# A change to a kernel

A Trainium2 kernel in Tile. Each change is traced through the code before it is run; then its result is given, and at the end why.

## The inputs

From the reference program:

~~~python
D_MODEL = 2048
BATCH = 1
SEQ = 256
DEPTH = 2
DEC_BATCH = 8
DEC_SEQ = 1
PAST_LEN = 1024
PAGE_SIZE = 128
MIX_WIDTH = D_MODEL
N_MEM = 256
MEM_HEADS = 4
MEM_HD = 128
MEM_Q_DIM = MEM_HEADS * MEM_HD
WINDOW = 128
SWA_HD = 64
SWA_Q_HEADS = (MIX_WIDTH - MEM_Q_DIM) // SWA_HD
SWA_KV_HEADS = 4
SWA_GROUP = SWA_Q_HEADS // SWA_KV_HEADS
SWA_Q_DIM = SWA_Q_HEADS * SWA_HD
SWA_KV_DIM = SWA_KV_HEADS * SWA_HD
N_BUCKETS = 32
MAX_DISTANCE = WINDOW
HG_DK = 128
HG_DV = 128
HG_HEADS = (MIX_WIDTH - MEM_Q_DIM) // HG_DV
HG_K_DIM = HG_HEADS * HG_DK
HG_V_DIM = HG_HEADS * HG_DV
HG_CHUNK = 64
N_SWA_LAYERS = (DEPTH + 1) // 2
N_HG_LAYERS = DEPTH // 2
SWA_SPLITS = (SWA_Q_DIM, SWA_KV_DIM, SWA_KV_DIM, MEM_Q_DIM, MIX_WIDTH)
HG_SPLITS = (HG_K_DIM, HG_K_DIM, HG_V_DIM, MEM_Q_DIM, MIX_WIDTH)
DEEPNORM_ALPHA = (2.0 * DEPTH) ** 0.25
DEEPNORM_BETA = (8.0 * DEPTH) ** -0.25
LN_EPS = 1e-5
RMS_EPS = 1e-6
kernel_name = 'swa_sink_hgrn2_memxattn_hybrid_step'
def setup_inputs(seed: int = 0) -> dict:
    key = jax.random.key(seed)
    ks = jax.random.split(key, 20)
    def nrm(k, shape, scale=1.0):
        return jax.random.normal(k, shape, jnp.float32) * scale
    win_buf = min(WINDOW, PAST_LEN)
    d_in = D_MODEL ** -0.5
    return {
        'x_prompt': nrm(ks[0], (BATCH, SEQ, D_MODEL)),
        'x_sample': nrm(ks[1], (DEC_BATCH, DEC_SEQ, D_MODEL)),
        'cache_mem_k': nrm(ks[2], (DEPTH, DEC_BATCH, N_MEM, MEM_HEADS, MEM_HD)),
        'cache_mem_v': nrm(ks[3], (DEPTH, DEC_BATCH, N_MEM, MEM_HEADS, MEM_HD)),
        'cache_swa_k': nrm(ks[4], (N_SWA_LAYERS, DEC_BATCH, win_buf, SWA_KV_HEADS, SWA_HD)),
        'cache_swa_v': nrm(ks[5], (N_SWA_LAYERS, DEC_BATCH, win_buf, SWA_KV_HEADS, SWA_HD)),
        'state_hgrn': nrm(ks[6], (N_HG_LAYERS, DEC_BATCH, HG_HEADS, HG_DK, HG_DV), 0.5),
        'mem_prompt': nrm(ks[7], (BATCH, N_MEM, D_MODEL)),
        'rel_bias': nrm(ks[8], (N_BUCKETS, SWA_Q_HEADS), 0.5),
        'swa_w_in': nrm(ks[9], (N_SWA_LAYERS, D_MODEL, sum(SWA_SPLITS)), d_in),
        'swa_sinks': nrm(ks[10], (N_SWA_LAYERS, SWA_Q_HEADS), 0.5),
        'hg_w_in': nrm(ks[11], (N_HG_LAYERS, D_MODEL, sum(HG_SPLITS)), d_in),
        'hg_lb_logits': nrm(ks[12], (DEPTH, HG_K_DIM)),
        'hg_norm_w': 1.0 + nrm(ks[13], (N_HG_LAYERS, HG_V_DIM), 0.02),
        'w_mem_k': nrm(ks[14], (DEPTH, D_MODEL, MEM_Q_DIM), d_in),
        'w_mem_v': nrm(ks[15], (DEPTH, D_MODEL, MEM_Q_DIM), d_in),
        'w_out': nrm(ks[16], (DEPTH, MIX_WIDTH, D_MODEL), DEEPNORM_BETA * MIX_WIDTH ** -0.5),
        'ln_w': 1.0 + nrm(ks[17], (DEPTH, D_MODEL), 0.02),
        'ln_b': nrm(ks[18], (DEPTH, D_MODEL), 0.02),
    }
def setup_inputs(seed=0):
    import zlib
    import numpy as np
    out = dict(_drawn_inputs(seed))
    spreads = {}
    factors = {'cache_mem_k': 4.951,
     'cache_mem_v': 3.771,
     'rel_bias': 3.549,
     'swa_sinks': 8.0,
     'hg_norm_w': 8.0}
    for name, (base, spread) in spreads.items():
        noise = np.random.default_rng([zlib.crc32(name.encode()), seed]).standard_normal(out[name].shape)
        drawn = base * np.exp(spread * noise) if base else spread * noise
        out[name] = jnp.asarray(drawn.astype(out[name].dtype))
    for name, factor in factors.items():
        out[name] = (out[name] * factor).astype(out[name].dtype)
    return out
~~~

## The kernel

This version passes the check below. Parts that the changes do not touch are left out, as marked.

~~~python
import math
from collections import deque
from contextlib import ExitStack
import numpy as np
import concourse.bass as bass
import concourse.tile as tile
from concourse import mybir
from concourse._compat import with_exitstack
F32 = mybir.dt.float32
F16 = mybir.dt.float16
I32 = mybir.dt.int32
AF = mybir.ActivationFunctionType
ALU = mybir.AluOpType
AX = mybir.AxisListType
P = 128
NC = 16
TP = 256
TS = 8
T = TP + TS
NQ = 12
LROW = P * 287 + 32
NM = 4
HD = 12
SW = 1024.0
SA = 8.0
SP = 1024.0
CP = 1.0 / (SW * SA)
CSWA = 0.125 / (SA * SA)
CMEM = (128.0 ** -0.5) / (SA * SA)
MASKED = -1.0e30
ALPHA = 4.0 ** 0.25
LN_EPS = 1e-5
RMS_EPS = 1e-6
LEVELS = (1, 2, 4, 8, 16, 32, 64)
NMASK = len(LEVELS) * 64
SM_LB = 0
SM_NORM = SM_LB + 2 * HD
SM_LNW = SM_NORM + HD
SM_LNB = SM_LNW + 2 * NC
SM_SINK = SM_LNB + 2 * NC
SM_N = SM_SINK + 26
class Stream:
    def __init__(self, nc, pool, nraw, nsplit):
        self.nc, self.pool = nc, pool
        self.nraw, self.nsplit = nraw, nsplit
        self.units = []
        self.raw = {}
        self.hl = {}
    def add(self, src, fn, scale=SW, pre=None, split=True):
        self.units.append((src, fn, scale, pre, split))
    def parts(self, i):
        n = 4 if i == 0 else 1
        w = 2048 // n
        return [slice(k * w, (k + 1) * w) for k in range(n)]
    def load(self, i):
        t = self.pool.tile([P, 2048], F32, tag="raw", name=f"raw{i}", bufs=self.nraw)
        for k, s in enumerate(self.parts(i)):
            self.nc.sync.dma_start(t[:, s], self.units[i][0][:, s])
            if i == 0:
                self.after_load(k)
        self.raw[i] = t
    def prep(self, i):
        _, _, scale, pre, split = self.units[i]
        raw = self.raw[i]
        if pre is not None:
            pre(raw)
        if not split:
            self.hl[i] = raw
            return
        hl = self.pool.tile([P, 2, 2048], F16, tag="hl", name=f"hl{i}", bufs=self.nsplit)
        for k, s in enumerate(self.parts(i)):
            if i == 0:
                self.before_split(k)
            self.nc.scalar.activation(hl[:, 0, s], raw[:, s], AF.Copy, scale=scale)
            self.nc.vector.scalar_tensor_tensor(
                hl[:, 1, s], raw[:, s], scale, hl[:, 0, s], op0=ALU.mult, op1=ALU.subtract
            )
        self.hl[i] = hl
    def run(self, pump):
        n = len(self.units)
        loaded = prepped = 0
        free = 0
        def loads():
            nonlocal loaded
            while loaded < n and loaded < free + self.nraw:
                self.load(loaded)
                loaded += 1
        loads()
        for i in range(n):
            while prepped < n and prepped < i + self.nsplit:
                self.prep(prepped)
                if self.units[prepped][4] and free == prepped:
                    free += 1
                prepped += 1
                loads()
            self.units[i][1](self.hl.pop(i))
            del self.raw[i]
            while free < prepped and (free <= i or self.units[free][4]):
                free += 1
            loads()
            pump(i)
@with_exitstack
def trunk_kernel(
    ctx: ExitStack,
    tc: tile.TileContext,
    xT: bass.AP,
    memT: bass.AP,
    w_in0: bass.AP,
    w_in1: bass.AP,
    w_mk: bass.AP,
    w_mv: bass.AP,
    w_o: bass.AP,
    c_mk: bass.AP,
    c_mv: bass.AP,
    c_sk: bass.AP,
    c_sv: bass.AP,
    state: bass.AP,
    small: bass.AP,
# ... lines 119 to 122 left out
    sel_d: bass.AP,
    y_o: bass.AP,
    mk_o: bass.AP,
    mv_o: bass.AP,
# ... lines 127 to 131 left out
    ss_o: bass.AP,
    dbg=None,
):
    nc = tc.nc
    mm = nc.tensor.matmul
    cp = ctx.enter_context(tc.tile_pool(name="cp", bufs=1))
    ps = ctx.enter_context(tc.tile_pool(name="ps", bufs=1, space=bass.MemoryType.PSUM))
    dp = ctx.enter_context(tc.tile_pool(name="dp", bufs=1, space=bass.MemoryType.DRAM))
    def bank(tag, bufs, name):
        return ps.tile([P, 512], F32, tag=tag, name=name, bufs=bufs)
    stream = Stream(nc, cp, 3, 3)
    xres = cp.tile([P, NC, T], F32, name="xres")
    small_t = cp.tile([P, SM_N], F32, name="small_t")
    nc.gpsimd.dma_start(small_t, small)
    ident = cp.tile([P, P], F32, name="ident")
    nc.gpsimd.dma_start(ident, ident_d)
    ident16 = cp.tile([P, P], F16, name="ident16")
    l0 = ExitStack()
    pm = l0.enter_context(tc.tile_pool(name="pm", bufs=1))
    rel_t = pm.tile([33, 24], F32, name="rel_t")
    nc.gpsimd.memset(rel_t[32:33], MASKED)
    nc.gpsimd.dma_start(rel_t[0:32], relb)
    oneh_t = pm.tile([33, 383 + P], F32, name="oneh_t")
    nc.scalar.dma_start(oneh_t, onehot_d)
    sinks_t = small_t[: TS * NQ, SM_SINK + 24 :]
    ones_ln = cp.tile([P, P], F32, name="ones_ln")
    nc.vector.memset(ones_ln, 1.0 / 2048.0)
    ones_rms = cp.tile([P, P], F32, name="ones_rms")
    nc.vector.memset(ones_rms, 1.0 / 128.0)
    eps_rms = cp.tile([P, 1], F32, name="eps_rms")
    nc.vector.memset(eps_rms, RMS_EPS)
    nsink = cp.tile([P, 24], F32, name="nsink")
    nsinks = pm.tile([TS * NQ, 2], F32, name="nsinks")
    lb = cp.tile([P, HD], F32, name="lb")
    hl_lb = cp.tile([P, 3, HD], F32, name="hl_lb")
    lbw = cp.tile([P, 4, HD], F32, name="lbw")
    l_t = pm.tile([24, 383], F32, name="l_t")
    l_d = dp.tile([24, LROW], F32, name="l_d")[:, :]
    bias_s = pm.tile([P, 2, NQ], F32, name="bias_s")
    def small_work():
        nc.vector.tensor_copy(ident16, ident)
        nc.vector.tensor_scalar_mul(nsink, small_t[:, SM_SINK : SM_SINK + 24], -1.0)
        nc.vector.tensor_scalar_mul(nsinks, sinks_t, -1.0)
        lg = small_t[:, SM_LB : SM_LB + 2 * HD].rearrange("p (l h) -> p l h", l=2)
        nc.vector.tensor_tensor(lbw[:, 0], lg[:, 0], lg[:, 1], op=ALU.max)
        for l in range(2):
            nc.vector.tensor_tensor(lbw[:, 1 + l], lg[:, l], lbw[:, 0], op=ALU.subtract)
        nc.scalar.activation(lbw[:, 1:3], lbw[:, 1:3], AF.Exp)
        nc.vector.tensor_tensor(lbw[:, 3], lbw[:, 1], lbw[:, 2], op=ALU.add)
        nc.vector.reciprocal(lbw[:, 0], lbw[:, 3])
        nc.vector.tensor_tensor(lbw[:, 1], lbw[:, 1], lbw[:, 0], op=ALU.mult)
        nc.vector.tensor_tensor(lbw[:, 2], lbw[:, 2], lbw[:, 0], op=ALU.mult)
        nc.vector.tensor_tensor(lbw[:, 3], lbw[:, 1], lbw[:, 2], op=ALU.add)
        nc.vector.tensor_tensor(lb, lbw[:, 3], lbw[:, 1], op=ALU.subtract)
        nc.vector.tensor_scalar(hl_lb[:, 0], lb, -0.5, 0.5, op0=ALU.mult, op1=ALU.add)
        nc.vector.tensor_scalar(hl_lb[:, 1], lb, 0.5, -0.5, op0=ALU.mult, op1=ALU.add)
        nc.vector.tensor_tensor(hl_lb[:, 2], lb, hl_lb[:, 0], op=ALU.add)
        lps = bank("sc", 2, "lps")
        mm(lps[:24, :383], rel_t, oneh_t[:, :383], start=True, stop=True)
        nc.vector.tensor_copy(l_t, lps[:24, :383])
        bps = bank("sc", 2, "bps")
        mm(bps[:, :24], oneh_t[:32, 383:], rel_t[:32], start=True, stop=True)
        nc.vector.tensor_copy(bias_s, bps[:, :24].rearrange("p (j a) -> p a j", a=2))
    def split_from(dst_hi, dst_lo, src, scale):
        nc.scalar.activation(dst_hi, src, AF.Copy, scale=scale)
        nc.vector.scalar_tensor_tensor(dst_lo, src, scale, dst_hi, op0=ALU.mult, op1=ALU.subtract)
    xhl = cp.tile([P, 2, NC, T], F16, name="xhl")
    mhl = pm.tile([P, 2, NC, TP], F16, name="mhl")
    mix = cp.tile([P, NC, T], F32, name="mix")
    bhl = cp.tile([P, 2, NC, T], F16, name="bhl")
    mqhl = cp.tile([P, 2, NM, T], F16, name="mqhl")
    mkhl = cp.tile([P, 2, NM, TP], F16, name="mkhl")
    mvhl = cp.tile([P, 2, 2, 512], F16, name="mvhl")
    def load_x(k):
        nc.sync.dma_start(xres[:, 4 * k : 4 * k + 4], xT[:, 4 * k : 4 * k + 4])
    def split_x(k):
        c = slice(4 * k, 4 * k + 4)
        split_from(xhl[:, 0, c], xhl[:, 1, c], xres[:, c], SA)
    stream.after_load, stream.before_split = load_x, split_x
    side = deque()
    def pump(n):
        for _ in range(n):
            while side:
                try:
                    next(side[0])
                    break
                except StopIteration:
                    side.popleft()
            if not side:
                return
    def drain():
        while side:
            for _ in side.popleft():
                pass
    def passes(out, lhs, rhs, start, stop):
        mm(out, lhs(0), rhs(0), start=start, stop=False)
        mm(out, lhs(0), rhs(1), start=False, stop=False)
        mm(out, lhs(1), rhs(0), start=False, stop=stop)
    def proj(hl, src, n, name):
        w = hl.rearrange("p s (c f) -> p s c f", c=NC)
        pt = bank("pj", 2, name)
        for c in range(NC):
            passes(pt[:, :n], lambda s: w[:, s, c], lambda s: src[:, s, c], c == 0, c == NC - 1)
        return pt[:, :n]
    p0 = l0.enter_context(tc.tile_pool(name="p0", bufs=1))
    qhl = p0.tile([P, 2, NQ, T], F16, name="qhl")
    kf = p0.tile([P, 2, T], F32, name="kf")
    khl = p0.tile([P, 2, 2, T], F16, name="khl")
    vf = p0.tile([P, 2, T], F32, name="vf")
    vhl = p0.tile([P, 2, 2, 256], F16, name="vhl")
    vsn = p0.tile([TS, 256], F32, name="vsn")
    tbias = {}
    def spread_bias(g):
        dst = bass.AP(tensor=l_d.tensor, offset=l_d.offset + g * 32 * 287, ap=[[LROW, 24], [288, 32], [1, 287]])
        src = l_t[:, 96 - 32 * g : 383 - 32 * g].unsqueeze(1).to_broadcast([24, 32, 287])
        nc.gpsimd.dma_start(dst, src)
    def load_bias(j):
        if j < NQ and j not in tbias:
            t = p0.tile([P, 2, 256], F32, tag="tb", name=f"tb{j}", bufs=2)
            src = bass.AP(tensor=l_d.tensor, offset=l_d.offset + 2 * j * LROW + 31, ap=[[287, P], [LROW, 2], [1, 256]])
            nc.sync.dma_start(t, src)
            tbias[j] = t
    def k_unit(p):
        def fn(hl):
            pt = proj(hl, xhl, T, f"k{p}")
            nc.scalar.activation(kf[:, p], pt, AF.Copy, scale=CP)
            split_from(khl[:, 0, p], khl[:, 1, p], pt, 1.0 / SW)
            if p == 1:
                nc.gpsimd.dma_start(kp_o, kf[:, :, P:TP])
        return fn
    def v_unit(p):
        def fn(hl):
            pt = proj(hl, xhl, T, f"v{p}")
            nc.scalar.activation(vf[:, p], pt, AF.Copy, scale=CP)
            if p == 1:
                nc.gpsimd.dma_start(vp_o, vf[:, :, P:TP])
            v_rows(p)
        return fn
    def v_rows(p):
        f = slice(p * P, (p + 1) * P)
        pt = bank("pt", 2, f"vt{p}")
        for n in range(2):
            nc.tensor.transpose(pt[:, n * P : (n + 1) * P], vf[:, p, n * P : (n + 1) * P], ident)
        nc.tensor.transpose(pt[:TS, 256:384], vf[:, p, TP:T], ident)
        src = pt[:, :256].rearrange("p (n f) -> p n f", n=2)
        split_from(vhl[:, 0, :, f], vhl[:, 1, :, f], src, SA)
        nc.vector.tensor_copy(vsn[:, f], pt[:TS, 256:384])
    def q_unit(j):
        def fn(hl):
            load_bias(j)
            load_bias(j + 1)
            pt = proj(hl, xhl, T, f"q{j}")
            split_from(qhl[:, 0, j], qhl[:, 1, j], pt, 1.0 / SW)
            side.append(swa_side(j))
        return fn
    def swa_side(j):
        pr = j // 6
        tb = tbias.pop(j)
        s = p0.tile([P, 2, 384], F32, tag="s", name=f"s{j}", bufs=2)
        nm = p0.tile([P, 2, 2], F32, tag="nm", name=f"nm{j}", bufs=2)
        z = p0.tile([P, 2, 2], F32, tag="z", name=f"z{j}", bufs=2)
        es = p0.tile([P, 2, 2], F32, tag="es", name=f"es{j}", bufs=2)
        seg = ((slice(0, P), slice(P, 256)), (slice(P, 384), slice(0, 256)))
        sc = [bank("sc", 2, f"sc{j}_{a}") for a in range(2)]
        for n in range(2):
            for a in range(2):
                r = slice(64 * a, 64 * a + 64)
                keys = slice(0, P) if n == 0 else slice(0, 256)
                passes(
                    sc[a][:, seg[n][0]],
                    lambda h: qhl[r, h, j, n * P : (n + 1) * P],
                    lambda h: khl[r, h, pr, keys],
                    True,
                    True,
                )
        for a in range(2):
# ... lines 308 to 337 left out
        for a in range(2):
            phl[a] = p0.tile([P, 2, 384], F16, tag="phl", name=f"phl{j}_{a}", bufs=2)
# ... lines 340 to 358 left out
    pss = {}
    def sk_pre(raw):
        v = raw.rearrange("p (r b k) -> p r b k", r=2, b=TS)
        nc.vector.tensor_copy(v[:, :, :, 0], kf[:, :, TP:T])
        nc.gpsimd.dma_start(ks_o, raw)
    def sk_unit(hl):
# ... lines 365 to 378 left out
        st = p0.tile([P, 2, TS, NQ], F32, name="st_s")
# ... lines 380 to 386 left out
        R = TS * NQ
# ... lines 388 to 390 left out
        rows = p0.tile([R, 2, P], F32, name="rows_sb")
        nm = p0.tile([R, 2], F32, name="nm_s")
        z = p0.tile([R, 2], F32, name="z_s")
        es = p0.tile([R, 2], F32, name="es_s")
# ... lines 395 to 408 left out
        phl = p0.tile([P, 2, 2, R], F16, name="phl_s")
        src = pb[:, : 2 * R].rearrange("p (a r) -> p a r", a=2)
        split_from(phl[:, 0], phl[:, 1], src, SP)
        pss["p"] = phl
    def sv_pre(raw):
        v = raw.rearrange("p (b f) -> p b f", b=TS)
        for b in range(TS):
            nc.gpsimd.dma_start(v[0:1, b], vsn[b : b + 1])
        nc.gpsimd.dma_start(vs_o, raw)
    def sv_unit(hl):
        v = hl.rearrange("p s (b f) -> p s b f", b=TS)
        phl = pss["p"]
# ... lines 421 to 437 left out
    def mq_unit(h):
        def fn(hl):
            pt = proj(hl, xhl, T, f"mq{h}")
            split_from(mqhl[:, 0, h], mqhl[:, 1, h], pt, 1.0 / SW)
        return fn
    def mk_unit(l, h):
        def fn(hl):
            pt = proj(hl, mhl, TP, f"mk{l}{h}")
            f = cp.tile([P, TP], F32, tag="ms", name=f"mkf{l}{h}", bufs=2)
            nc.scalar.activation(f, pt, AF.Copy, scale=CP)
            nc.gpsimd.dma_start(mk_o[l, :, h], f)
            split_from(mkhl[:, 0, h], mkhl[:, 1, h], pt, 1.0 / SW)
        return fn
    mvp = {}
    def mv_unit(l, t):
        def fn(hl):
            w = hl.rearrange("p s (c f) -> p s c f", c=4)
            if t == 0:
                mvp[l] = [bank("pj", 2, f"mv{l}{m}") for m in range(2)]
            for m in range(2):
                for c in range(4):
                    cc = 4 * t + c
                    ms = slice(m * P, (m + 1) * P)
                    out = mvp[l][m]
                    mm(out, mhl[:, 0, cc, ms], w[:, 0, c], start=cc == 0, stop=False)
                    mm(out, mhl[:, 0, cc, ms], w[:, 1, c], start=False, stop=False)
                    mm(out, mhl[:, 1, cc, ms], w[:, 0, c], start=False, stop=cc == NC - 1)
            if t == 3:
                for m in range(2):
                    f = cp.tile([P, 512], F32, tag="ms", name=f"mvf{l}{m}", bufs=2)
                    nc.scalar.activation(f, mvp[l][m], AF.Copy, scale=CP)
                    nc.gpsimd.dma_start(mv_o[l, :, m], f)
                    split_from(mvhl[:, 0, m], mvhl[:, 1, m], mvp[l][m], 1.0 / SW)
        return fn
    def memp_side(l, h):
        sc = bank("sc", 2, f"msc{l}{h}")
        s = cp.tile([P, 2, TP], F32, tag="ms", name=f"ms{l}{h}", bufs=2)
        nm = cp.tile([P, 2], F32, tag="mnm", name=f"mnm{l}{h}", bufs=2)
        z = cp.tile([P, 2], F32, tag="mz", name=f"mz{l}{h}", bufs=2)
# ... lines 477 to 487 left out
        pt = bank("pt", 2, f"mpt{l}{h}")
# ... lines 489 to 491 left out
        phl = cp.tile([P, 2, 512], F16, tag="mphl", name=f"mphl{l}{h}", bufs=2)
# ... lines 493 to 506 left out
    def ck_unit(l, t):
        def fn(hl):
            v = hl.rearrange("p s (b h m) -> p s b h m", b=2, h=NM)
            if t == 0:
                mst["s"] = bank("ms", 1, f"mss{l}")
            sv = mst["s"][:, :128].rearrange("p (m r s) -> p m r s", m=2, s=2)
            for bb in range(2):
                b = 2 * t + bb
                for h in range(NM):
                    for m in range(2):
                        r = b * NM + h
                        ms = slice(m * P, (m + 1) * P)
                        mm(sv[:, m, r], v[:, 0, bb, h, ms], mqhl[:, :, h, TP + b], start=True, stop=False)
                        mm(sv[:, m, r, 0:1], v[:, 1, bb, h, ms], mqhl[:, 0, h, TP + b : TP + b + 1], start=False, stop=True)
            if t == 3:
                mems_soft(l)
        return fn
    def mems_soft(l):
        R = TS * NM
        sv = mst["s"][:, :128].rearrange("p (r s) -> p r s", s=2)
        st = cp.tile([P, 2 * R], F32, tag="mst", name=f"mst{l}")
# ... lines 528 to 531 left out
        rows = cp.tile([R, TP], F32, tag="mrows", name=f"mrows{l}")
        nm = cp.tile([R, 1], F32, tag="mrnm", name=f"mrnm{l}")
        z = cp.tile([R, 1], F32, tag="mrz", name=f"mrz{l}")
        nc.vector.tensor_reduce(nm, pr[:R, :TP], axis=AX.X, op=ALU.max, negate=True)
        nc.vector.tensor_scalar_mul(nm, nm, CMEM)
        nc.scalar.activation(rows, pr[:R, :TP], AF.Exp, bias=nm, scale=CMEM, accum_out=z)
        nc.vector.reciprocal(z, z)
        nc.vector.tensor_scalar_mul(rows, rows, z)
# ... lines 540 to 542 left out
        phl = cp.tile([P, 2 * R, 2], F16, tag="msphl", name=f"msphl{l}")
        split_from(phl[:, :, 0], phl[:, :, 1], pb[:, : 2 * R], SP)
        mst["p"] = phl
    def cv_unit(l, t):
        def fn(hl):
            v = hl.rearrange("p s (b m f) -> p s b m f", b=2, m=2)
            R = TS * NM
            phl = mst["p"].rearrange("p (m r) s -> p m r s", m=2)
            if t == 0:
                mst["o"] = bank("ms", 1, f"mso{l}")
            ov = mst["o"][:, :64].rearrange("p (h b s) -> p h b s", h=NM, s=2)
            for bb in range(2):
                b = 2 * t + bb
                for h in range(NM):
                    r = b * NM + h
                    f = slice(h * P, (h + 1) * P)
                    for m in range(2):
                        mm(ov[:, h, b], v[:, 0, bb, m, f], phl[:, m, r], start=m == 0, stop=False)
                        mm(ov[:, h, b, 0:1], v[:, 1, bb, m, f], phl[:, m, r, 0:1], start=False, stop=m == 1)
            if t == 3:
                so = cp.tile([P, NM, TS], F32, tag="mso", name=f"msos{l}")
                nc.vector.tensor_reduce(so, ov, axis=AX.X, op=ALU.add)
                nc.scalar.activation(mix[:, NQ:, TP:T], so, AF.Copy, scale=1.0 / (SA * SP))
                done[l].add("mem")
        return fn
    def gate_unit(l, j):
        def fn(hl):
            pt = proj(hl, xhl, T, f"g{l}{j}")
            a = cp.tile([P, T], F32, tag="sil", name=f"sil{l}{j}", bufs=3)
            silu2(a, pt)
            fin[l].append((a, j))
            if len(fin[l]) >= 3:
                gate_fin(l)
        return fn
    fin = {0: deque(), 1: deque()}
    done = {0: set(), 1: set()}
    def gate_fin(l):
        a, j = fin[l].popleft()
        while j not in done[l]:
            pump(1)
        assert (("swa" if l == 0 else j) if j < NQ else "mem") in done[l]
        nc.vector.scalar_tensor_tensor(a, a, 0.5 * CP * SA, mix[:, j], op0=ALU.mult, op1=ALU.mult)
        nc.scalar.activation(bhl[:, 0, j], a, AF.Copy)
        nc.vector.tensor_tensor(bhl[:, 1, j], a, bhl[:, 0, j], op=ALU.subtract)
    def silu2(out, pt):
        nc.scalar.activation(out, pt, AF.Tanh, scale=0.5 * CP)
        nc.vector.scalar_tensor_tensor(out, out, 1.0, pt, op0=ALU.add, op1=ALU.mult)
    acc = {}
    def out_unit(l, i):
        def fn(hl):
            if i == 0:
                drain()
                while fin[l]:
                    gate_fin(l)
                for s in range(2):
                    acc[s] = cp.tile([P, T], F32, tag=f"acc{s}", name=f"acc{l}{s}")
            pt = proj(hl, bhl, T, f"o{l}{i}")
            z = xres[:, i]
            nc.vector.scalar_tensor_tensor(z, z, ALPHA / CP, pt, op0=ALU.mult, op1=ALU.add)
            if i == 0:
                first = nc.scalar.activation(acc[1], z, AF.Square)
                nc.scalar.activation(acc[0], z, AF.Copy)
                with tc.issue_after(first.ins):
                    nc.scalar.preload_act_table_set("natural_log_exp_and_others")
            elif i == NC - 1:
                acc[2] = cp.tile([P, T], F32, tag="sq", name=f"sq{l}{i}", bufs=2)
                nc.scalar.activation(acc[2], z, AF.Square)
            else:
                sq = cp.tile([P, T], F32, tag="sq", name=f"sq{l}{i}", bufs=2)
                nc.scalar.activation(sq, z, AF.Square)
                nc.vector.tensor_tensor(acc[0], acc[0], z, op=ALU.add)
                nc.vector.tensor_tensor(acc[1], acc[1], sq, op=ALU.add)
            if i == NC - 1:
                side.append(layer_norm(l))
                if l == 1:
                    drain()
        return fn
    def layer_norm(l):
        pm = bank("sc", 2, f"lnm{l}")
        pq = bank("sc", 2, f"lnq{l}")
        for i, t in enumerate((acc[0], xres[:, NC - 1])):
            mm(pm[:, :T], ones_ln, t, start=i == 0, stop=i == 1)
        for i, t in enumerate((acc[1], acc[2])):
            mm(pq[:, :T], ones_ln, t, start=i == 0, stop=i == 1)
        mean = cp.tile([P, T], F32, tag="mean", name=f"mean{l}")
        rstd = cp.tile([P, T], F32, tag="rstd", name=f"rstd{l}")
        nc.scalar.activation(rstd, pm[:, :T], AF.Square)
        nc.vector.tensor_copy(mean, pm[:, :T])
        eps = LN_EPS / (CP * CP)
        nc.vector.scalar_tensor_tensor(rstd, pq[:, :T], eps, rstd, op0=ALU.add, op1=ALU.subtract)
        r0 = cp.tile([P, T], F32, tag="sq", name=f"r0{l}", bufs=2)
        nc.scalar.activation(r0, rstd, AF.Ln)
        nc.scalar.activation(r0, r0, AF.Exp, scale=-0.5)
        nc.vector.tensor_tensor(rstd, rstd, r0, op=ALU.mult)
        nc.vector.scalar_tensor_tensor(rstd, rstd, -0.5, r0, op0=ALU.mult, op1=ALU.mult)
        nc.vector.scalar_tensor_tensor(rstd, rstd, 1.5, r0, op0=ALU.add, op1=ALU.mult)
        for i in range(NC):
            z = xres[:, i]
            k = l * NC + i
            w, b = (small_t[:, o + k : o + k + 1] for o in (SM_LNW, SM_LNB))
            eng = nc.gpsimd if l == 1 and i >= 9 else nc.vector
            eng.tensor_tensor(z, z, mean, op=ALU.subtract)
            nc.vector.scalar_tensor_tensor(z, z, w, rstd, op0=ALU.mult, op1=ALU.mult)
            nc.scalar.activation(z, z, AF.Identity, bias=b)
            if l == 0:
                split_from(xhl[:, 0, i], xhl[:, 1, i], z, SA)
                if i % 2 == 1:
                    yield
            elif i % 4 == 3 or i >= 13:
                f = i - 3 if i < 12 else (12 if i == 13 else i)
                eng = nc.scalar if i % 2 else nc.sync
                eng.dma_start(y_o[:, f : i + 1], xres[:, f : i + 1])
        if l == 0 and dbg is not None:
            nc.sync.dma_start(dbg, xres)
        yield
    def mem_unit(q):
        def fn(raw):
            v = raw.rearrange("p (c m) -> p c m", c=8)
            split_from(mhl[:, 0, 8 * q : 8 * q + 8], mhl[:, 1, 8 * q : 8 * q + 8], v, SA)
        return fn
    NB0 = {"k": 12, "v": 14, "q": 0, "mq": 16, "g": 20}
    NB1 = {"q": 0, "f": 12, "v": 24, "mq": 36, "g": 40}
    def wb(w, i):
        return w[i].rearrange("p c f -> p (c f)")
    for p in range(2):
        stream.add(wb(w_in0, NB0["k"] + p), k_unit(p))
    for p in range(2):
        stream.add(wb(w_in0, NB0["v"] + p), v_unit(p))
    for q in range(2):
        stream.add(memT[:, 8 * q : 8 * q + 8].rearrange("p c m -> p (c m)"), mem_unit(q), split=False)
    for j in range(NQ):
        stream.add(wb(w_in0, NB0["q"] + j), q_unit(j))
    for h in range(NM):
        stream.add(wb(w_in0, NB0["mq"] + h), mq_unit(h))
    for h in range(NM):
        stream.add(wb(w_mk[0], h), mk_unit(0, h))
    for t in range(4):
        stream.add(wb(w_mv[0], t), mv_unit(0, t))
    def with_side(fn, gens):
        def f(hl):
            fn(hl)
            side.extend(g() for g in gens)
        return f
    n_mem0 = len(stream.units)
    stream.units[n_mem0 - 1] = (
        stream.units[n_mem0 - 1][0],
        with_side(stream.units[n_mem0 - 1][1], [lambda h=h: memp_side(0, h) for h in range(NM)]),
        *stream.units[n_mem0 - 1][2:],
    )
    gates = {0: [lambda j=j: stream.add(wb(w_in0, NB0["g"] + j), gate_unit(0, j)) for j in range(NC)]}
    stream.add(c_sk, sk_unit, SA, sk_pre)
    gates[0][0]()
    gates[0][1]()
    stream.add(c_sv, sv_unit, SA, sv_pre)
    for t in range(4):
        stream.add(c_mk[0, t], ck_unit(0, t), SA)
        gates[0][2 + t]()
    gates[0][6]()
    for t in range(4):
        stream.add(c_mv[0, t], cv_unit(0, t), SA)
        gates[0][7 + t]()
    for j in range(11, NC):
        gates[0][j]()
    for i in range(NC):
        stream.add(wb(w_o[0], i), out_unit(0, i))
    for h in range(NM):
# ... lines 709 to 712 left out
    H = {}
    def open_l1():
        l0.close()
        p1 = l1.enter_context(tc.tile_pool(name="p1", bufs=1))
        H["p"] = p1
        H["mask"] = p1.tile([P, NMASK + P], I32, name="mask_t")
        nc.gpsimd.dma_start(H["mask"], mask_d)
        H["sel"] = p1.tile([2 * TS, TS, P], F16, name="sel_t")
        nc.gpsimd.dma_start(H["sel"], sel_d)
        H["st"] = [p1.tile([P, 4, P], F32, name=f"stt{i}") for i in range(2)]
        for t in H["st"]:
            nc.gpsimd.memset(t, 0.0)
    def f_unit(h):
        def fn(hl):
# ... lines 727 to 732 left out
            if i == 0:
                cur["fg"] = p1.tile([P, 2, T], F32, tag="fg", name=f"fg{h}", bufs=2)
                cur["kk"] = p1.tile([P, 2, T], F32, tag="kk", name=f"kk{h}", bufs=2)
                cur["ks8"] = p1.tile([P, 2, TS], F32, tag="ks8", name=f"ks8{h}", bufs=2)
            fg, kk, ks8 = cur["fg"][:, i], cur["kk"][:, i], cur["ks8"][:, i]
            th = p1.tile([P, T], F32, tag="th", name=f"th{h}", bufs=2)
            nc.scalar.activation(th, pt, AF.Tanh, scale=0.5 * CP)
            half, nhalf, mid = (hl_lb[:, k, h : h + 1] for k in range(3))
            nc.vector.tensor_scalar(fg, th, half, mid, op0=ALU.mult, op1=ALU.add)
            nc.vector.tensor_scalar(kk, th, nhalf, half, op0=ALU.mult, op1=ALU.add)
            nc.vector.tensor_scalar_mul(ks8, kk[:, TP:T], 1.0 / SA)
        return fn
    cur = {}
    def hq_unit(h):
        def fn(hl):
            p1 = H["p"]
            pt = proj(hl, xhl, T, f"hq{h}")
            if h % 2 == 0:
                cur["q"] = p1.tile([P, 2, T], F32, tag="hq", name=f"hqs{h}", bufs=2)
            silu2(cur["q"][:, h % 2], pt)
            if h % 2 == 1:
                side.append(hg_side(h // 2, cur["q"], cur["vn"], cur["fg"], cur["kk"]))
        return fn
    def hv_unit(h):
        def fn(hl):
            p1 = H["p"]
            i = h % 2
            pt = proj(hl, xhl, T, f"hv{h}")
            if i == 0:
                cur["vn"] = p1.tile([P, 2, 2, P], F32, tag="vn", name=f"vn{h}", bufs=2)
                cur["vr"] = p1.tile([2 * TS, 2, P], F16, tag="vr", name=f"vr{h}", bufs=2)
            vt = p1.tile([P, T], F32, tag="vt", name=f"hvt{h}", bufs=2)
            vs = p1.tile([P, 2 * TS], F16, tag="vs", name=f"vs{h}", bufs=2)
            nc.scalar.activation(vt, pt, AF.Copy, scale=CP)
            split_from(vs[:, :TS], vs[:, TS:], pt[:, TP:T], 1.0 / SW)
            hv_rows(h, vt, vs, cur["vn"], cur["vr"])
        return fn
    def hv_rows(h, vt, vs, vn, vr):
        i = h % 2
        pt = bank("pt", 2, f"hvp{h}")
        for c in range(2):
            nc.tensor.transpose(pt[:, c * P : (c + 1) * P], vt[:, c * P : (c + 1) * P], ident)
        nc.scalar.activation(vn[:, i].rearrange("p c v -> p (c v)"), pt[:, :256], AF.Copy)
        p16 = ps.tile([2 * TS, P], F16, tag="pt", name=f"hvr{h}", bufs=2)
        nc.tensor.transpose(p16, vs, ident16)
        nc.vector.tensor_copy(vr[:, i], p16)
    osb = {}
    def hg_side(pi, q, vn, fg, kk):
        p1, mask = H["p"], H["mask"]
        h0 = 2 * pi
        K = kk[:, :, :TP]
        Q = q[:, :, :TP]
# ... lines 785 to 792 left out
        qa = p1.tile([P, 2, TP], F32, tag="qa", name=f"qa{pi}", bufs=2)
        nc.vector.tensor_tensor(qa, Q, fg[:, :, :TP], op=ALU.mult)
        prod = p1.tile([P, 2 * TP], F32, tag="prod", name=f"prod{pi}", bufs=2)
# ... lines 796 to 830 left out
        kn = p1.tile([P, 4, P], F32, tag="kn", name=f"kn{pi}", bufs=1)
        nc.scalar.activation(kn.rearrange("p a k -> p (a k)"), pk, AF.Copy)
        yield
        pu = bank("pt", 2, f"pu{pi}")
        for hc in range(4):
            mm(pu[:, hc * P : (hc + 1) * P], kn[:, hc], vn[:, hc // 2, hc % 2], start=True, stop=True)
        puv = pu.rearrange("p (i c v) -> p i c v", i=2, c=2)
        s1 = p1.tile([P, 2, P], F32, tag="s1", name=f"s1{pi}", bufs=2)
        s2 = p1.tile([P, 2, P], F32, tag="s2", name=f"s2{pi}", bufs=2)
        nc.scalar.activation(s1, puv[:, :, 0], AF.Copy)
        for i in range(2):
            nc.vector.scalar_tensor_tensor(s2[:, i], s1[:, i], eg[:, i : i + 1], puv[:, i, 1], op0=ALU.mult, op1=ALU.add)
        nc.gpsimd.dma_start(sp_o[:, h0 : h0 + 2], s2)
        po = bank("pv", 1, f"hpo{pi}")
        for i in range(2):
            mm(po[:, i * TP : i * TP + P], vn[:, i, 0], st[:, 2 * i], start=True, stop=True)
            mm(po[:, i * TP + P : (i + 1) * TP], vn[:, i, 1], st[:, 2 * i + 1], start=True, stop=False)
            mm(po[:, i * TP + P : (i + 1) * TP], s1[:, i], qe[:, i], start=False, stop=True)
        o = osb[pi]
        nc.scalar.activation(o[:, :, :TP], po.rearrange("p (i t) -> p i t", i=2), AF.Copy, scale=0.5 * CP)
        yield
        sqs = []
        for i in range(2):
            sq = p1.tile([P, T], F32, tag="osq", name=f"osq{pi}{i}", bufs=2)
            nc.scalar.activation(sq, o[:, i], AF.Square)
            pm = bank("sc", 2, f"rms{pi}{i}")
            mm(pm[:, :T], ones_rms, sq, start=True, stop=True)
            nc.scalar.activation(sq, pm[:, :T], AF.Ln, bias=eps_rms)
            sqs.append(sq)
        for i in range(2):
            sq = sqs[i]
            nc.scalar.activation(sq, sq, AF.Exp, scale=-0.5)
            h = h0 + i
            nc.vector.scalar_tensor_tensor(
# ... lines 865 to 868 left out
    def state_unit(pi):
        def fn(raw):
            p1 = H["p"]
            R = raw.rearrange("p (i b v) -> p i b v", i=2, b=TS)
            q, vr, fgs, ks8 = cur["q"], cur["vr"], cur["fg"][:, :, TP:T], cur["ks8"]
            osb[pi] = p1.tile([P, 2, T], F32, tag="osb", name=f"osb{pi}", bufs=2)
            po = bank("ms", 1, f"hos{pi}")
            for i in range(2):
                h = 2 * pi + i
                for g in range(2):
                    pvb = bank("pt", 2, f"vb{h}{g}")
                    for bb in range(4):
                        mm(pvb[:, bb * P : (bb + 1) * P], H["sel"][:, 4 * g + bb], vr[:, i], start=True, stop=True)
                    for bb in range(4):
                        b = 4 * g + bb
                        s = R[:, i, b]
                        nc.scalar.activation(s, s, AF.Copy, scale=fgs[:, i, b : b + 1])
                        nc.vector.scalar_tensor_tensor(
                            s, pvb[:, bb * P : (bb + 1) * P], ks8[:, i, b : b + 1], s, op0=ALU.mult, op1=ALU.add
                        )
                        mm(po[:, i * TS + b : i * TS + b + 1], s, q[:, i, TP + b : TP + b + 1], start=True, stop=True)
            nc.gpsimd.dma_start(ss_o[pi], raw)
            nc.vector.tensor_scalar_mul(osb[pi][:, :, TP:T], po[:, : 2 * TS].rearrange("p (i b) -> p i b", i=2), 0.5 * CP)
        return fn
    for pi in range(HD // 2):
        for part, unit in (("f", f_unit), ("v", hv_unit), ("q", hq_unit)):
            for i in range(2):
                stream.add(wb(w_in1, NB1[part] + 2 * pi + i), unit(2 * pi + i))
        stream.add(state[pi], state_unit(pi), split=False)
    for h in range(NM):
        stream.add(wb(w_in1, NB1["mq"] + h), mq_unit(h))
    def mem1_sides(fn):
        return with_side(fn, [lambda h=h: memp_side(1, h) for h in range(NM)])
    u = stream.units[-1]
    stream.units[-1] = (u[0], mem1_sides(u[1]), *u[2:])
    def g1(j):
        stream.add(wb(w_in1, NB1["g"] + j), gate_unit(1, j))
    for t in range(4):
        stream.add(c_mk[1, t], ck_unit(1, t), SA)
        g1(t)
    for t in range(4):
        stream.add(c_mv[1, t], cv_unit(1, t), SA)
        g1(4 + t)
    for j in range(8, NC):
        g1(j)
    for i in range(NC):
        stream.add(wb(w_o[1], i), out_unit(1, i))
    def after(i):
        if i == 1:
            small_work()
        if 1 <= i < 5:
            spread_bias(i - 1)
        pump(1)
    stream.run(after)
    l1.close()
def _swa_heads():
    out = []
    for j in range(NQ):
        for a in range(2):
            out.append((2 * (j // 6) + a) * 6 + j % 6)
    return out
def _bucket(d):
    n = np.maximum(d, 0)
    nf = np.maximum(n, 1).astype(np.float32)
    big = 16 + (np.log(nf / np.float32(16)) / np.float32(math.log(8.0)) * np.float32(16)).astype(np.int32)
    return np.where(n < 16, n, np.minimum(big, 31))
def _constants():
# ... lines 936 to 946 left out
    for i, h in enumerate(LEVELS):
        col = np.arange(64)
        t = (col // h) * 2 * h + h + col % h
        m[:, i * 64 : (i + 1) * 64] = (s[:, None] // (2 * h) == t[None] // (2 * h)) & (s[:, None] % (2 * h) < h)
    m[:, NMASK:] = np.eye(P, dtype=np.int32)
    c["mask"] = m
# ... lines 953 to 958 left out
def _blocks(w):
    k, n = w.shape
    return np.ascontiguousarray(w.reshape(k // P, P, n // P, P).transpose(2, 1, 0, 3))
def layout(x):
# ... lines 963 to 967 left out
    tok = np.concatenate([x["x_prompt"][0], x["x_sample"][:, 0]], 0)
    a["xT"] = tok.T.reshape(NC, P, T).transpose(1, 0, 2)
    a["memT"] = x["mem_prompt"][0].T.reshape(NC, P, TP).transpose(1, 0, 2)
    w = x["swa_w_in"][0]
    a["w_in0"] = _blocks(np.concatenate([w[:, hcols], w[:, 1536:2560], w[:, 2560:][:, perm]], 1))
# ... lines 973 to 980 left out
    sk = x["cache_swa_k"][0].reshape(8, 128, 2, 2, 64)
    a["c_sk"] = sk.transpose(3, 4, 2, 0, 1).reshape(P, 2048)
    a["c_sv"] = x["cache_swa_v"][0].reshape(8, 128, 256).transpose(1, 0, 2).reshape(P, 2048)
    st = x["state_hgrn"][0].reshape(8, 6, 2, 128, 128)
    a["state"] = st.transpose(1, 3, 2, 0, 4).reshape(6, P, 2048)
    lbl = x["hg_lb_logits"].reshape(2, HD, P).transpose(2, 0, 1).reshape(P, 2 * HD)
    nw = x["hg_norm_w"][0].reshape(HD, P).T
    lnw = x["ln_w"].reshape(2, NC, P).transpose(2, 0, 1).reshape(P, 2 * NC)
    lnb = x["ln_b"].reshape(2, NC, P).transpose(2, 0, 1).reshape(P, 2 * NC)
    sinks = x["swa_sinks"][0][heads]
    rows = np.resize(sinks.reshape(NQ, 2), (P, 2))
# ... lines 992 to 995 left out
OUTS = {
    "y": (P, NC, T),
    "mk": (2, P, NM, TP),
    "mv": (2, P, 2, 512),
# ... lines 1000 to 1006 left out
def unlayout(r):
    y = r["y"].transpose(2, 1, 0).reshape(T, 2048)
    mk = r["mk"].transpose(0, 3, 2, 1)[:, None]
    mv = r["mv"].transpose(0, 2, 1, 3).reshape(2, 1, 256, 4, 128)
    order = np.concatenate([np.arange(1, P), [0]])
    def tk(a):
        return a.transpose(2, 1, 0).reshape(1, 1, P, 4, 64)
# ... lines 1014 to 1019 left out
INS = [
# ... lines 1021 to 1023 left out
def kernel(**inputs):
# ... lines 1025 to 1030 left out
    for name in INS:
        a = data[name]
        arrays[f"in_{name}"] = a
        args.append(nc.dram_tensor(f"in_{name}", a.shape, mybir.dt.from_np(a.dtype), kind="ExternalInput").ap())
    for name, shape in OUTS.items():
        args.append(nc.dram_tensor(f"out_{name}", shape, F32, kind="ExternalOutput").ap())
# ... lines 1037 to 1041 left out
~~~

## The check

Each version is built for the chip and then run in the instruction-level simulator with its race detector on. The run must end, and the outputs must be finite and agree with the reference within bounds. A version can fail by a data race, a semaphore race, a deadlock, NaN or inf, wrong values, a read of memory that it has not written, or a refusal by the build. The simulator fills memory that was never written with NaN and refuses most reads of bytes that still belong to an earlier tile. Tile gives a tile its slot at its first write; tiles of one tag take their slots in the order in which the code first writes them, while other ready work may be reordered; a deadlock over slots is found when the kernel is built.

## Change 1, to the kernel above

~~~diff
--- before.py
+++ after.py
@@ -648,10 +648,9 @@
                 split_from(xhl[:, 0, i], xhl[:, 1, i], z, SA)
                 if i % 2 == 1:
                     yield
-            elif i % 4 == 3 or i >= 13:
-                f = i - 3 if i < 12 else (12 if i == 13 else i)
-                eng = nc.scalar if i % 2 else nc.sync
-                eng.dma_start(y_o[:, f : i + 1], xres[:, f : i + 1])
+            elif i % 2 == 1 or i == NC - 2:
+                f = i - 1 if i < NC - 2 else i
+                nc.sync.dma_start(y_o[:, f : i + 1], xres[:, f : i + 1])
         if l == 0 and dbg is not None:
             nc.sync.dma_start(dbg, xres)
         yield
@@ -668,10 +667,11 @@
         stream.add(wb(w_in0, NB0["k"] + p), k_unit(p))
     for p in range(2):
         stream.add(wb(w_in0, NB0["v"] + p), v_unit(p))
-    for q in range(2):
-        stream.add(memT[:, 8 * q : 8 * q + 8].rearrange("p c m -> p (c m)"), mem_unit(q), split=False)
     for j in range(NQ):
         stream.add(wb(w_in0, NB0["q"] + j), q_unit(j))
+        if j in (6, 9):
+            q = (j - 6) // 3
+            stream.add(memT[:, 8 * q : 8 * q + 8].rearrange("p c m -> p (c m)"), mem_unit(q), split=False)
     for h in range(NM):
         stream.add(wb(w_in0, NB0["mq"] + h), mq_unit(h))
     for h in range(NM):
~~~

### Trace

1. The diff, hunk by hunk.
   - Hunk 1, `layer_norm`, branch for l == 1: alters which i triggers a store of `xres` to `y_o`, the start `f`, and the issuing engine (always `nc.sync`, formerly scalar or sync). Touches `xres`, `y_o`.
   - Hunk 2a: removes the two `memT` units from stream positions 4 and 5.
   - Hunk 2b: adds them after q units j = 6 and j = 9, with q = (j - 6) // 3. Touches `raw` slots (3), `hl` slots (3), `mhl`, and the unit indices seen by `after`.

2. Coverage of `y_o`. The condition is `i % 2 == 1 or i == 14`, NC = 16. i=1: f=0, columns 0..1. i=3: 2..3. A middle trip, i=7: 6..7. i=13: 13 < 14, f=12, columns 12..13. i=14: f=14, column 14. i=15: 15 < 14 is false, f=15, column 15. All 16 columns are stored, each once.

3. Are the stored columns final? For i=13 the store reads `xres[:, 12:14]`, last written by `nc.scalar.activation(z, z, AF.Identity, bias=b)` at i=12 and 13, both traced earlier. Tile derives the read-after-write waits from access history. For i >= 9 the subtraction is on gpsimd, before those writes in the same chain. Later trips write other columns. Closed by the activation line preceding the branch.

4. Engine legality: `nc.sync.dma_start` is a plain fp32 SBUF-to-DRAM copy, no cast. Each store has 128 partitions and at most 2 × 264 contiguous elements per partition, far below the descriptor limit the Trainium skill's DMA page gives. Ten former-style issues become nine on one queue; destinations are disjoint, so completion order does not matter.

5. Is the q index right? j=6 gives (0)//3 = 0; j=9 gives 3//3 = 1. `memT[:, 0:8]` and `memT[:, 8:16]` are both loaded, each 8 × 256 = 2048 columns, matching the raw tile. The loop variable `q` is passed by value through `mem_unit(q)`.

6. Who reads `mhl` first? `mk_unit(0, h)` calls `proj(hl, mhl, TP, ...)`. New order: k0 k1 v0 v1 (0–3), q0..q6 (4–10), mem0 (11), q7..q9 (12–14), mem1 (15), q10 q11 (16, 17), mq0..3 (18–21), mk from 22. Both writes to `mhl` are traced at 11 and 15, before 22. Later `mk_unit(1, h)` units, presumably in partly omitted additions, also lie after. Closed.

7. Does the stream bookkeeping survive unsplit units mid-stream? For a split unit `prep` frees the raw slot at prep; an unsplit one is freed when run. At i=8: `prepped < 11`, so units up to 10 are prepped, free = 11, and loads reach 13. At i=9, unit 11 is prepped: `hl[11] = raw`, not split, free stays 11. At i=10, unit 12 is prepped; free is 11, not 12, so no increment; loaded stays 14. At i=11, unit 13 is prepped, free still 11; loads cap is 14. Raw tiles 11, 12, 13 hold the three slots, all loaded. Then `mem_unit` runs, and the loop `free <= i or self.units[free][4]` moves free 11→12→13→14, stopping at prepped=14. Loads 14, 15, 16 follow.

8. Does prep ever touch an unloaded raw? At i=11 prepped reaches 13 < loaded 14. At i=12 unit 14 is prepped, loaded 17 afterwards at least. Unit 15 (mem1) is prepped at 13, unit 16 at 14, unit 17 at 15; loaded = 15 + 3 = 18. No `self.raw[i]` KeyError. Slot reuse: raw14, raw15 and raw16 are loaded in code order after `mem_unit`'s reads of raw11 and the splits of 12 and 13 were traced, so each can take a slot that these free. No cycle.

9. Do `hl` slots deadlock? At i=11 hl holds 12 and 13, with unit 11 using none. At i=12 hl14 is allocated, slot of hl10, already consumed. Unsplit units only lower pressure.

10. `after` is keyed on unit indices. `small_work` at i=1 and `spread_bias` at 1..4 write `l_d`; `load_bias(0)` now occurs in q0, unit 4, formerly unit 6. The call order is `self.units[i][1](...)` before `pump(i)`. So at i=4, `load_bias(0)` and `load_bias(1)` trace before `spread_bias(3)`, which is called in after(4).

11. Which rows of `l_d` does `spread_bias(3)` fill? Offset 96*287, rows at 288 steps, 32 rows of 287, for all 24 heads: elements 27552 up to 36767. `load_bias(0)` reads offset 31 + 287p + 0..255 for p to 127: for p=97, 27870 onward, inside group 3. Those bytes are unwritten when the read is traced. Group 2 ends at 64*287 + 31*288 + 286 = 27582, well short.

12. Tile orders the read before that later write, a WAR, so the read meets NaN-filled DRAM. It reaches `tb0` and `tb1`, later used by `swa_side` (partly left out). Formerly q0 was unit 6, after all four spreads.

13. Weighed: hunk 1 and the stream slots close. The early bias load is certain on every schedule: `tb0` and `tb1` take unwritten DRAM for the high partitions. The forecast is a read of never-written memory, met first at that DMA; NaN downstream is the alternate label.

Verdict before the run: it reads memory that it has not written, or goes out of bounds (chance of passing: 4 in 100).

### Result

The version produced NaN or inf.

~~~text
NonfiniteError: l_d_89 has 16384 nan elements, 25%
~~~

## Trying a fix

Steps 10 to 12 found this fault. `l_d_89` is `l_d`; 16384 is 32 partitions × 2 heads × 256 columns, 25% of the 65536 elements one bias tile reads. Partition 96 belongs too: it starts at 27583, just past 27582. All four spreads must precede unit 4.

~~~diff
--- before.py
+++ after.py
@@ -917,6 +917,7 @@
         if i == 1:
             small_work()
-        if 1 <= i < 5:
-            spread_bias(i - 1)
+        if 1 <= i < 3:
+            spread_bias(2 * i - 2)
+            spread_bias(2 * i - 1)
         pump(1)
     stream.run(after)
~~~

Groups 0 and 1 are now spread after unit 1, once `small_work` has written `l_t`, and groups 2 and 3 after unit 2. All precede q0 at unit 4, so its load waits for every row it reads. Group order, and so the overlap of neighbouring groups, is unchanged, and no tile is added. The spreads wait only on early work, so no cycle appears. The remaining risk is a fault in left-out parts that the NaN hid. Chance of passing: 92 in 100.

The patched version passed the check.

The passing run confirms that group 3's late spread was the only fault that the check found in change 1; the patched version was not run on a chip. The patch cures the fault and keeps both hunks. It gives up one spread per unit. That all four spreads must precede unit 4 holds while the first `load_bias` stays in unit 4. The loads could instead move from `q_unit` to the start of `swa_side`, which for pair 0 first runs in the `pump(1)` that follows `spread_bias(3)` in `after(4)`; this was not tried.

## Why change 1 failed

Tile takes dependencies from traced order, so a write traced later cannot feed an earlier read, and the simulator's NaN fill shows the gap. Before the change, the two `memT` units at indices 4 and 5 protected the load.

On a chip (not run) the read would return whatever DRAM held, so partitions 96 to 127 of the biases for pairs 0 and 1 would be right only by chance: harm too.

The trace in hindsight. The forecast was right in its cause, though the label reported is NaN, which step 13 named only as the alternate. Steps 10 and 11 decided it, and the patched version, which passes, bears them out.

Step 4 is false: "Ten former-style issues become nine". The old condition fires at i = 3, 7, 11, 13, 14 and 15, six stores; nine is right for the new one.

Step 10 is false in saying that `small_work` writes `l_d`: it writes `l_t`, which `spread_bias` copies into `l_d`.

Step 11's "up to 36767" holds only as an exclusive bound: the last element is 27552 + 8928 + 286 = 36766. Its example of p = 97 is right, but the gap already begins at p = 96.

Step 8's "prepped reaches 13 < loaded 14" is false of the counter: `prepped` reaches 14, as step 7 says, and equals `loaded`. The last unit prepped is 13, which is loaded, so the conclusion stands.

Step 6 presumes the position of left-out additions, and step 12's use inside `swa_side` rests on partly left-out lines. No second fault was named, and none showed in the run of the patched version.

To carry over. When stream units are reordered in a kernel whose `after(i)` hook is keyed on unit index, recompute each index and check that each write made by a hook is still traced before the first read that needs the bytes it writes.
